# A change to a kernel

A Trainium2 kernel in raw Bass. Each change is traced through the code before it is run; then its result is given, and at the end why.

## The inputs

From the reference program:

~~~python
D_MODEL = 1024
BATCH = 1
SEQ = 256
DEPTH = 2
HEAD_DIM = 64
RET_HEADS = 4
RET_DK = 64
RET_DV = 128
DIL_HEADS = 4
SB_HEADS = 4
MIX_WIDTH = RET_HEADS * RET_DV + DIL_HEADS * HEAD_DIM + SB_HEADS * HEAD_DIM
IN_SIZES = (RET_HEADS * RET_DK, RET_HEADS * RET_DK, RET_HEADS * RET_DV, RET_HEADS * RET_DV,
            DIL_HEADS * HEAD_DIM, DIL_HEADS * HEAD_DIM, DIL_HEADS * HEAD_DIM,
            SB_HEADS * HEAD_DIM, SB_HEADS * HEAD_DIM, SB_HEADS * HEAD_DIM)
IN_WIDTH = sum(IN_SIZES)
D_FF = 2816
BLOCK = 128
RET_CHUNK = 128
WINDOWS = (128, 512, 2048)
DILATIONS = (1, 4, 16)
ROPE_THETA = 10000.0
ALPHA = (2.0 * DEPTH) ** 0.25
BETA = (8.0 * DEPTH) ** -0.25
LN_EPS = 1e-5
GN_EPS = 1e-6
FFN_RES = 0.5
N_MOD = 9
GRID_W = 64
CTX_LEN = 256
N_Q_HEADS = 8
N_KV_HEADS = 2
ATTN_WIDTH = N_Q_HEADS * HEAD_DIM
KV_WIDTH = N_KV_HEADS * HEAD_DIM
Q_BLOCK = 128
POOL_WINDOWS = (2, 4, 8, 16)
N_POOL_GROUPS = 4
POOL_GROUP_DIM = 128
CONV_WIDTH = D_MODEL
CONV_K = 3
def setup_inputs(seed=0):
    out = dict(first_inputs(seed))
    for name, value in second_inputs(seed + 1).items():
        if name != "x":
            out[name + "_2"] = value
    return out
def setup_inputs(seed=0):
    import zlib
    import numpy as np
    out = dict(_drawn_inputs(seed))
    spreads = {}
    factors = {'b_ada': 5.326,
     'ctx_2': 8.0,
     'c_ctx_2': 5.193,
     'b_mod_2': 8.0,
     'q_norm_g_2': 8.0,
     'k_norm_g_2': 8.0,
     'pool_scale_2': 8.0}
    for name, (base, spread) in spreads.items():
        noise = np.random.default_rng([zlib.crc32(name.encode()), seed]).standard_normal(out[name].shape)
        drawn = base * np.exp(spread * noise) if base else spread * noise
        out[name] = __import__('jax').numpy.asarray(drawn.astype(out[name].dtype))
    for name, factor in factors.items():
        out[name] = (out[name] * factor).astype(out[name].dtype)
    return out
~~~

## The kernel

This version passes the check below. Parts that the changes do not touch are left out, as marked.

~~~python
from contextlib import ExitStack
import numpy as np
import concourse.bass as bass
from concourse import mybir
F32 = mybir.dt.float32
R32 = mybir.dt.float32r
ALU = mybir.AluOpType
ACT = mybir.ActivationFunctionType
AX_X = mybir.AxisListType.X
P = 128
S = 256
TT = S // P
D = 1024
KC = D // P
# ... lines 15 to 45 left out
SLOTS = 12
# ... lines 47 to 52 left out
    def at(self, name, inst=0):
        return inst * len(self.names) + self.names.index(name) + 1
    def sig(self, name):
        assert self.names[self.next] == name, (self.names[self.next], name)
        self.next = (self.next + 1) % len(self.names)
        return self.s
# ... lines 59 to 95 left out
    pool = np.zeros((4, S, S))
    for g, w in enumerate((2, 4, 8, 16)):
        for q in range(S):
            lo, hi = max(q - w // 2, 0), min(q + w // 2, S)
            pool[g, lo:hi, q] += 1.0 / (hi - lo)
            pool[g, q, q] -= 1.0
    out["pool"] = pool.reshape(4, TT, P, S).transpose(2, 0, 1, 3).astype(np.float32)
    return out
CONSTS = ("ident", "ones", "later", "strict", "decay", "windows", "closed", "rope1")
CONSTS2 = ("pool", "w_grp", "rope2", "qk_gain", "p_scale", "w_router", "conv_w", "slot_no")
def build(nc, A, out):
    with ExitStack() as ctx:
        def sb(name, shape):
            return ctx.enter_context(nc.sbuf_tensor(name, shape, F32))
        def sem(name):
            return ctx.enter_context(nc.semaphore(name))
        def steps(name, names):
            return Steps(sem(name), names)
        ds = bass.ds
        ctx.enter_context(nc.allow_non_contiguous_dma(reason="modulation rows are read as columns"))
# ... lines 116 to 127 stand in the diff
        first_mod = [W_mod[:, 0, :], W_mod[:, 1, :]] + [W[:, s, :] for s in (6, 7, 3, 4, 5)] + [W_mod[:, 0, :]]
        gate_row = sb("gate_row", [P, D])
        gain_row = sb("gain_row", [P, D])
        att_0 = sb("att_0", [P, D])
        mod_acc = sb("mod_acc", [P, D])
        mod_bias = sb("mod_bias", [P, 256])
        mod_out = sb("mod_out", [P, 256])
        first_row = [mod_out, mod_acc[:, 0:256]]
        cond = sb("cond", [P, JOBS, KC])
        cond_now = sb("cond_now", [P, KC, 32])
        mix_bias = [mod_bias, cond_now[:, :, :].rearrange("p k n -> p (k n)")]
        mix_acc = [mod_acc, att_0, mod_acc, mod_acc, mod_acc]
        cvec = sb("cvec_sb", [P, 2, 3, KC])
        ctx_mod = cvec[:, 0, 0:2, :]
        shift_c = sb("shift_c", [P, KC])
        scale_c = sb("scale_c", [P, KC])
        u_scale = sb("u_scale", [P, KC])
        u_shift = sb("u_shift", [P, KC])
        gain_c = sb("gain_c", [P, KC])
        bias_c = sb("bias_c", [P, KC])
        inv = sb("inv", [P, TT])
        stats = sb("stats", [P, 8, 6])
        mv = sb("mv", [P, 8, 2])
        rstd = sb("rstd", [P, 8])
        neg_max = sb("neg_max", [P, 2, 4])
# ... lines 153 to 159 stand in the diff
            v = of[:, at:at + n]
            names = "abcd"[:len(shape)]
            if len(shape) > 1:
                v = v.rearrange(f"p ({' '.join(names)}) -> p {' '.join(names)}", **dict(zip(names[:-1], shape)))
            return v
        def carve(at, *shape):
            assert at + int(np.prod(shape)) <= SCR, (at, shape)
            return part(scr, at, *shape)
        silu_g = part(att_0, 0, 2, S)
        h_now = part(att_0, 512, 2, S)
        gu_hi = part(parts, 0, 2, 2, KC, P)
        gu_lo = part(parts, 4096, 2, 2, KC, P)
        d_hi = part(parts, 8192, 2, D)
        d_lo = part(parts, 10240, 2, D)
        u_hi = part(parts, 12288, KC, S)
        u_lo = part(parts, 14336, KC, S)
        h_hi = part(parts, 16384, 2, S)
        h_lo = part(parts, 16896, 2, S)
        proj = carve(0, TT, IN_W)
        kT = carve(6144, 6, S)
        att = [part(att_0, 0, 2, 3 * P), y_tok[:, :, 0:3 * P]]
# ... lines 181 to 184 left out
        proj2 = carve(0, TT, MIX2_W)
        ctx_kv = carve(2560, TT, 256)
        kT2 = carve(3072, 512)
        prob = carve(3584, 2, 512)
        probT = carve(4608, 2, 512)
        ctx_uT = carve(5632, KC, S)
        squares = carve(5632, TT, 12 * HD)
        pooledT = part(att_0, 0, 4, S)
        ctx_tok = part(qm[:, 4:12, :].rearrange("p a b -> p (a b)"), 0, TT, D)
        wm0, wm1 = W_mod[:, 0, :], W_mod[:, 1, :]
        pool_c = part(wm0, 0, 4, TT, S)
        bias_late = wm0[:, 0:D]
        w_grp = part(wm1, 0, 4, P)
        rope2 = part(wm1, 512, 2, TT, 32)
        qk_gain = part(wm1, 640, 2, HD)
        p_scale = wm1[:, 768:772]
        routeT = part(wm1, 800, 2, 32)
        slot_no = wm1[:, 880:1008]
        route = part(wm1, 1024, 4, S)
        w_router = part(mod_acc, 0, LAYERS, KC * EXPERTS)
# ... lines 205 to 214 stand in the diff
        e_h = carve(4608, S)
        e_hT = carve(4864, 2, P)
        spare = [wm0, part(qm[:, :, :].rearrange("p a b -> p (a b)"), 0, 2048), tmp[:, :, :].rearrange("p a b -> p (a b)"),
                 uT[:, :, :].rearrange("p a b -> p (a b)")]
        R = carve(5120, D)
        G_now = carve(6144, TT, P)
        GT = carve(6400, S)
        sel = carve(6656, TT, EXPERTS * CAP)
        s_const = sem("constants_loaded")
        s_cvec = sem("conditions_loaded")
        pe_cols = sem("first_columns_in_psum")
        s_const2 = sem("constants2_loaded")
        s_x = sem("x_loaded")
        landed = [sem(f"landed{s}") for s in range(SLOTS)]
        spare_landed = [sem(f"spare_landed{s}") for s in range(SPARE)]
        first_landed = [sem(f"first_mod_landed{c}") for c in range(8)]
        mod_landed = [sem(f"mod_landed{s}") for s in range(2)]
        mod_freed = [sem(f"mod_freed{s}") for s in range(2)]
        bias_landed = sem("mod_bias_landed")
# ... lines 234 to 245 left out
        u_low = sem("uT_low")
# ... lines 247 to 262 left out
        pn_x = sem("x_tok_tiles")
        s_ctx = sem("ctx_loaded")
        ctx_cols = sem("ctx_shift_scale_landed")
        qm_clean = sem("qm_zeroed_again")
        tr_pe = sem("turned_banks")
        tr_act = sem("uT_half_act")
        tr_dve = sem("uT_half_dve")
        s_out = sem("out_stored")
        m_pe = steps("mixer_pe", "p30 p31 p40 p41 p50 qk2 p51 qk3 p00 qk4 qk5 A0 p01 A1 B0 p10 C0 A2 B1 p11 C1 A3 B2 p20 C2 "
                     "qk0 qk1 B3 A4 C3 A5 C4 C5 p21 out".split())
        m_act = steps("mixer_act", "ev30 ev31 ev40 ev41 ev50 qk2 ev51 ev00 qk4 exp0 ev01 ln1 PT0 ev10 exp2 a1 ev11 PT2 ln3 "
                      "ev20 qk0 a3 gn_sqrt ev21 silu_g".split())
        m_dve = steps("mixer_dve", "rot1 qk3 qk5 max0 p0 na1 rot0 lk1 max2 s1 y0 am1 p2 y1 na3 lk3 y2 qk1 s3 r4 am3 r5 y3 "
                      "gn_var y".split())
        m2_pe = steps("mix2_pe", "c0 c1 p00 p01 p10 p11 p02 p12 kT q pool0 pool1 S0 S1 grp0 grp1 T0 S2".split()
                      + sum([([f"T{n + 1}"] if n < 15 else []) + [f"V{n}"] + ([f"S{n + 3}"] if n < 13 else [])
                             for n in range(16)], [])
                      + ["yT0", "yT1", "out"])
        m2_act = steps("mix2_act", "c0 c1 p00 p01 p10 p11 rms p02 p12 kT q e0 e1 grp0 grp1 PT0".split()
# ... lines 282 to 290 stand in the diff
        e_pe = steps("expert_pe", [f"k{k}" for k in range(KC)] + ["gT", "hT"] + [f"d{q}" for q in range(4)] + ["out"])
        e_act = steps("expert_act", ["silu", "hT", "R"])
        e_dve = steps("expert_dve", ["xG", "h", "gT", "R"])
        FFN_TILES = 2 * LAYERS * TILES
        MIXIN_S, MIXOUT_S = (7, 0, 6, 1, 2), (3, 4, 5, 8)
        STEPS = 2 * PAIRS + 1
        LAYER_FILLS = [STEPS + 1] * 3 + [STEPS] * 3 + [3] + [2] * 5
        fills = [LAYERS * n for n in LAYER_FILLS]
        before = {}
        for phase, slots_, units in (("in", MIXIN_S, 1), ("out", MIXOUT_S, 1), ("moe0", range(SLOTS), 2 * EXPERTS),
                                     ("cin", range(SLOTS), 1), ("cout", range(4), 1),
                                     ("moe1", range(SLOTS), 2 * EXPERTS)):
            for s in slots_:
                before[phase, s] = fills[s]
                fills[s] += units - (2 if phase.startswith("moe") and s < SPARE else 0)
        def slot_landed(phase, s):
            return 16 * before[phase, s] + 16 * (2 if phase.startswith("moe") else 1)
        def expert_landed(layer, s, e, first):
            return e * 32 + (slot_landed(f"moe{layer}", s) - (32 if s < SPARE and not first else 0))
        block = ctx.enter_context(nc.Block())
        @block.sync
        def _(sp):
# ... lines 313 to 342 left out
            def step_weights(l, k, parity, j, used, between=lambda: None):
# ... lines 344 to 346 left out
                for n in range(2):
                    src = A[names[n]][ds(l, 1), :, ds(j * STEP, STEP)]
                    sp.dma_start(part(W[:, b + n, :], 0, KC, STEP), src.rearrange("a (k p) n -> p (a k) n", p=P)
                                 ).then_inc(landed[b + n], 16)
# ... lines 351 to 353 left out
                sp.dma_start(part(W[:, b + 2, :], 0, 2, D), src.rearrange("a (k p) n -> p (a k) n", p=P)
                             ).then_inc(landed[b + 2], 16)
# ... lines 356 to 370 left out
            for l in range(LAYERS):
# ... lines 372 to 375 left out
                for u in range(MIX_USES):
# ... lines 377 to 379 left out
                    if u < 2:
                        sp.wait_ge(pn_x, l * 6 + 2)
# ... lines 382 to 386 left out
                    if u < MIX_IN_USES:
                        g, half = MIX_GROUPS[u // 2], u % 2
                        src = A["w_in"][ds(l, 1), 512 * half:512 * half + 512, 512 * g:512 * g + 512]
                        dst = part(W[:, s, :], 0, 4, 512)
                    else:
                        r0 = 256 * (u - MIX_IN_USES)
                        src = A["w_out"][ds(l, 1), r0:r0 + 256, :]
                        dst = part(W[:, s, :], 0, 2, D)
                    sp.dma_start(dst, src.rearrange("a (k p) n -> p (a k) n", p=P)).then_inc(landed[s], 16)
                ffn_stream(l, 1)
            sp.wait_ge(m_pe.s, m_pe.at("out", LAYERS - 1))
            for g in (2, 0, 1, 3, 4):
# ... lines 399 to 402 left out
                sp.dma_start(part(W[:, s, :], 0, KC, 256),
                             A["w_mix_in"][:, 256 * g:256 * g + 256].rearrange("(k p) n -> p k n", p=P)
                             ).then_inc(landed[s], 16)
            def rows_of(w, s, g):
                sp.dma_start(part(W[:, s, :], 0, 2, D), w[256 * g:256 * g + 256, :].rearrange("(k p) n -> p k n", p=P)
                             ).then_inc(landed[s], 16)
# ... lines 409 to 412 left out
            def expert_slot(layer, e, s, into=None, done=None):
                if s < KC:
                    to = W[:, s, :] if into is None else into
                    for n, w in enumerate((A["w_exp_gate"], A["w_exp_up"])):
                        sp.dma_start(to[:, D * n:D * n + D], w[layer, ds(e, 1), P * s:P * s + P, :]
                                     .rearrange("a p n -> p (a n)")).then_inc(landed[s] if done is None else done, 16)
                else:
                    r0 = 256 * (s - KC)
                    sp.dma_start(part(W[:, s, :], 0, 2, D), A["w_exp_down"][layer, ds(e, 1), r0:r0 + 256, :]
                                 .rearrange("a (k p) n -> p (a k) n", p=P)).then_inc(landed[s], 32)
            def slot_use(s):
                return f"k{s}" if s < KC else f"d{s - KC}"
            def expert_stream(layer, first_wait):
# ... lines 426 to 429 left out
                for s in range(SPARE):
                    if s == 2:
                        sp.wait_ge(pn_x, 2 * (6 + 2 * layer) + 4)
# ... lines 433 to 449 left out
            for u in range(12):
                sp.wait_ge(e_pe.s, e_pe.at(slot_use(u), EXPERTS - 1))
                c0 = D * (u % 3) + 256 * (u // 3)
                sp.dma_start(part(W[:, u, :], 0, KC, 256), A["w_conv_in"][:, c0:c0 + 256]
                             .rearrange("(k p) n -> p k n", p=P)).then_inc(landed[u], 16)
            for s in range(4):
                sp.wait_ge(cv_pe.s, cv_pe.at(f"f{2 * (s // 3) + 1}"))
                rows_of(A["w_conv_out"], s, s)
            free = {s: (cv_pe.s, cv_pe.at(f"f{2 * (s // 3) + 1}")) for s in range(4, SLOTS)}
            free |= {s: (cv_pe.s, cv_pe.at("out")) for s in range(4)}
            expert_stream(1, free)
            for t in range(TT):
                sp.wait_ge(pn_x, 2 + 2 * 9 + t + 1)
# ... lines 463 to 465 left out
        def _(pool):
# ... lines 467 to 480 left out
            def gate(s, row, need=None):
                if need is not None:
                    pool.wait_ge(mod_stored, need)
                pool.wait_ge(pn_x, s * 2 + 2)
# ... lines 485 to 505 left out
            pool.memset(qm[:, 0:6, :], 0.0).then_inc(zeroed, 1)
            pool.memset(qm[:, 6:12, :], 0.0).then_inc(zeroed, 1)
# ... lines 508 to 528 left out
            pool.memset(qm[:, 4:8, :], 0.0).then_inc(qm_clean, 1)
# ... lines 530 to 541 left out
        def _(pe):
            ident = K["ident"]
            def mod_quarter(job, done, c, bank=6, first=None):
# ... lines 545 to 553 left out
                for kk in range(2):
                    for q in range(4):
                        ins = pe.matmul(psum[32 * q:32 * q + 32, bank, 0:256], cond_now[:, 2 * c + kk, :],
                                        part(w, 0, 2, D)[:, kk, 256 * q:256 * q + 256],
                                        start=(c == 0 and kk == 0), stop=(c == 3 and kk == 1), skip_group_check=True)
                ins.then_inc(mod_freed[c % 2], 1)
            def mod_sum(job, bank=6, acc=mod_acc):
                pe.wait_ge(mod_freed[1], job * 2 + 2)
                pe.wait_ge(mod_taken, job)
                for q in range(4):
                    ins = pe.matmul(psum[32 * q:32 * q + 32, bank, 0:256], K["ones"][:, 0:32], acc[:, 256 * q:256 * q + 256],
                                    start=True, stop=True, skip_group_check=True)
# ... lines 566 to 575 left out
            def turn_tile(ready, t):
                pe.wait_ge(pn_x, ready)
# ... lines 578 to 582 left out
            def turn_tiles(first):
                for t in range(TT):
                    turn_tile(first + t, t)
# ... lines 586 to 590 left out
            def ffn(l, k):
                f0 = 1 + l * (2 * TILES) + k * TILES
                def gate_up(t, i=0):
# ... lines 594 to 596 left out
                    for g in range(2):
                        for n, (w, u) in enumerate(((gu_hi, u_hi), (gu_lo, u_hi), (gu_hi, u_lo))):
                            if t == 0 and g == 0 and n == 2:
                                pe.wait_ge(u_low, l * 2 + (k + 1))
# ... lines 601 to 605 left out
                def down(t, i=0):
                    pe.wait_ge(lo_d, f0 + i * 4 + (t + 1))
                    pe.wait_ge(dve_h, f0 + i * 4 + (t + 1))
                    for tt in range(TT):
                        for n, (h_, w) in enumerate(((h_hi, d_hi), (h_hi, d_lo), (h_lo, d_hi))):
                            for h in range(2):
                                ins = pe.matmul(psum[:, 2 * tt + h, :], h_[:, t % 2, P * tt:P * tt + P],
                                                w[:, t % 2, 512 * h:512 * h + 512], start=(t == 0 and n == 0),
                                                stop=(t == TILES - 1 and n == 2), skip_group_check=True)
# ... lines 615 to 628 left out
            def times_rows(src, slots, between=lambda: None):
                at = []
                for tt in range(TT):
                    for kc in range(KC):
                        if tt == 0 and kc % 2 == 0:
                            at.append(slots(kc // 2))
                        w = part(W[:, at[kc // 2], :], 0, 2, D)
                        for h in range(2):
                            ins = pe.matmul(psum[:, 2 * tt + h, :], src[:, kc, P * tt:P * tt + P],
                                            w[:, kc % 2, 512 * h:512 * h + 512], start=(kc == 0), stop=(kc == KC - 1),
                                            skip_group_check=True)
# ... lines 640 to 643 left out
            def mixer(l):
                def slot(u):
                    s = MIX_S[u]
                    n = STEPS // 2 + 2 if s < 3 else MIX_S[:u + 1].count(s)
                    pe.wait_ge(landed[s], (l * LAYER_FILLS[s] + n) * 16)
                    return s
                def project(g, t, bank):
                    for kc in range(KC):
                        u = 2 * MIX_GROUPS.index(g) + kc // 4
                        s = slot(u) if kc % 4 == 0 else MIX_S[u]
                        ins = pe.matmul(psum[:, bank, :], uT[:, kc, P * t:P * t + P],
                                        part(W[:, s, :], 0, 4, 512)[:, kc % 4, :], start=(kc == 0), stop=(kc == KC - 1))
# ... lines 656 to 665 left out
                def scores(b):
                    kind, hb = ATT[b]
                    for hh in range(2):
                        q, k_ = qm[:, NH * kind + 2 * hb + hh, :], kT[:, 2 * kind + hb, :]
# ... lines 670 to 677 left out
                def second(b):
# ... lines 679 to 685 left out
                    else:
                        pe.wait_ge(m_dve.s, m_dve.at(f"lk{b}", l))
                        for hh in range(2):
                            lk = stb_z[:, hh, :]
                            pe.matmul(bk[:, hh, 0:3 * P], K["later"][:, :], lk, start=True, stop=False, skip_group_check=True)
                            ins = pe.matmul(bk[:, hh, P:S], K["ones"][:, :], lk[:, S:3 * P], start=False, stop=True,
                                            skip_group_check=True)
# ... lines 693 to 774 left out
                times_rows(uT, lambda u: slot(MIX_IN_USES + u), lambda: row_sum(4)).then_inc(m_pe.sig("out"), 1)
# ... lines 776 to 785 left out
            for l in range(LAYERS):
                turn_tiles(6 * l + 1)
                turned(l * 4)
                ffn(l, 0)
                turn_tiles(6 * l + 3)
                turned(l * 4 + 1)
                mixer(l)
                turn_tiles(6 * l + 5)
# ... lines 794 to 797 left out
            def in_slot(phase, s):
                pe.wait_ge(landed[s], slot_landed(phase, s))
                return s
            for t in range(TT):
                turn_tile(13 + t, t)
                s = in_slot("in", MIXIN_S[2]) if t == 0 else MIXIN_S[2]
                if t == 0:
                    pe.wait_ge(pn_var, 11)
                for kc in range(KC):
                    ins = pe.matmul(psum[:, t, 0:256], ctx_uT[:, kc, P * t:P * t + P], part(W[:, s, :], 0, KC, 256)[:, kc, :],
# ... lines 808 to 810 left out
            for t, b in ((0, 0), (0, 1), (1, 0), (1, 1), (0, 2), (1, 2)):
                if t == 0 and b < 2:
                    pe.wait_ge(m2_act.s, m2_act.at(f"c{b}"))
                for n, g in enumerate(((0, 1), (2,), (3, 4))[b]):
                    s = in_slot("in", MIXIN_S[g]) if t == 0 else MIXIN_S[g]
                    for kc in range(KC):
                        ins = pe.matmul(psum[:, 3 * t + b, 256 * n:256 * n + 256], uT[:, kc, P * t:P * t + P],
                                        part(W[:, s, :], 0, KC, 256)[:, kc, :], start=(kc == 0), stop=(kc == KC - 1))
# ... lines 819 to 838 left out
            def qk2(n):
                h, t = n // 2, n % 2
                pe.matmul(psum[:, 4 + n % 2, :], qm[:, 2 * (h % 4) + h // 4, P * t:P * t + P], kT2[:, :],
# ... lines 842 to 879 left out
            times_rows(uT, lambda u: in_slot("out", MIXOUT_S[u])).then_inc(m2_pe.sig("out"), 1)
            def experts(layer):
                for t in range(TT):
                    for kc in range(KC):
                        ins = pe.matmul(psum[:, 4, EXPERTS * t:EXPERTS * t + EXPERTS], uT[:, kc, P * t:P * t + P],
# ... lines 885 to 890 left out
                pe.wait_ge(r_dve.s, r_dve.at("slot", layer))
# ... lines 892 to 903 left out
                def expert(e, first, extra=False):
                    E = e + EXPERTS * layer
                    pe.wait_ge(e_dve.s, e_dve.at("xG", E))
                    for kc in range(KC):
# ... lines 908 to 910 left out
                        else:
                            pe.wait_ge(landed[kc], expert_landed(layer, kc, e, first))
                            w = part(W[:, kc, :], 0, 2, 4, 256)
                        for q in range(4):
                            ins = pe.matmul(psum[32 * q:32 * q + 32, 4, :].rearrange("p (g n) -> p g n", g=2),
                                            xe_now[:, kc, :], w[:, :, q, :], start=(kc == 0), stop=(kc == KC - 1),
                                            skip_group_check=True)
# ... lines 918 to 934 left out
                    for c in range(KC):
                        s = KC + c // 2
                        if c % 2 == 0:
                            pe.wait_ge(landed[s], expert_landed(layer, s, e, first))
                        for q in range(4):
                            ins = pe.matmul(psum[32 * q:32 * q + 32, 6, 0:256], e_hT[:, c % 2, 32 * (c // 2):32 * (c // 2) + 32],
                                            part(W[:, s, :], 0, 2, D)[:, c % 2, 256 * q:256 * q + 256],
                                            start=(c == 0), stop=(c == KC - 1), skip_group_check=True)
                        if c % 2:
                            ins.then_inc(e_pe.sig(f"d{c // 2}"), 1)
                    pe.wait_ge(e_act.s, e_act.at("R", E))
                    pe.wait_ge(e_dve.s, e_dve.at("R", E))
                    if first:
                        pe.wait_ge(r_act.s, r_act.at("s6", layer))
                        pe.wait_ge(r_dve.s, r_dve.at("s7", layer))
                    for tt in range(TT):
                        for h in range(2):
                            ins = pe.matmul(psum[:, 2 * tt + h, :], GT[:, P * tt:P * tt + P], R[:, 512 * h:512 * h + 512],
                                            start=first, stop=True, skip_group_check=True)
                    ins.then_inc(e_pe.sig("out"), 1)
                expert(0, True)
                expert(1, False, True)
                with pe.Fori(2, EXPERTS) as e:
                    expert(e, False)
            turn_tiles(15)
            turned(10)
            experts(0)
            turn_tiles(17)
            turned(11)
# ... lines 964 to 977 stand in the diff
            turn_tiles(19)
            turned(12)
            experts(1)
        @block.scalar
        def _(act):
            copy = ACT.Identity
            def mod_row(job, row=mod_out):
                act.wait_ge(mod_taken, job + 1)
                act.dma_start(mod_rows[ds(job, 1), :].rearrange("a (h n) -> (a h) n", h=4), row[0:97:32, :]
                              ).then_inc(mod_stored, 16)
            def turn(inst):
                for b in range(2):
                    act.wait_ge(tr_pe, inst * 4 + (b + 1))
                    for q in range(2):
                        ins = act.activation(uT[:, 2 * b + q, :], psum[:, 4 + b, S * q:S * q + S], copy)
                ins.then_inc(tr_act, 1)
            def turn_tiles(inst, s, split=False):
                act.wait_ge(tr_pe, inst * 4 + 3)
                for kc in range(KC // 2):
                    src = psum[:, 6, P * kc:P * kc + P]
                    ins = act.activation(uT[:, kc, P:S], src, copy, bias=u_shift[:, kc:kc + 1], scale=u_scale[:, kc:kc + 1])
                if split:
                    act.drain()
                    ins = act.activation(u_hi[:, 0:4, :], uT[:, 0:4, :], copy)
                ins.then_inc(tr_act, 1)
            def turn_first(inst, s):
                act.wait_ge(cols_ready, s + 1)
                for kc in range(KC):
# ... lines 1006 to 1008 left out
                    ins = act.activation(uT[:, kc, 0:P], src, copy, bias=u_shift[:, kc:kc + 1], scale=u_scale[:, kc:kc + 1])
# ... lines 1010 to 1013 left out
            def norm_turn(s, inst, split=False):
                root(s - 1, 0)
                turn_first(inst, s)
                root(s - 1, 1)
                turn_tiles(inst, s, split)
# ... lines 1019 to 1022 left out
            def high_gate_up(l, k, t, i=0):
                f0 = 1 + l * (2 * TILES) + k * TILES
                b, n = weights(l, k, t, i)
                if t % 2 == 0:
                    act.wait_ge(landed[b], n)
                    act.wait_ge(landed[b + 1], n)
                act.wait_ge(pe_gu, f0 + i * 4 + (t - 1) if t else max(f0 - 1, 1))
                for g in range(2):
                    ins = act.activation(gu_hi[:, t % 2, g, :, :],
                                         part(W[:, b + g, :], 0, KC, STEP)[:, :, P * (t % 2):P * (t % 2) + P], copy)
                ins.then_inc(hi_gu, 1)
            def ffn(l, k, then=None):
                f0 = 1 + l * (2 * TILES) + k * TILES
                def high_down(t, i=0):
                    b, n = weights(l, k, t, i)
                    if t % 2 == 0:
                        act.wait_ge(landed[b + 2], n)
                    act.wait_ge(pe_down, f0 + i * 4 + (t - 1) if t else f0)
                    act.activation(d_hi[:, t % 2, :], part(W[:, b + 2, :], 0, 2, D)[:, t % 2, :], copy
# ... lines 1042 to 1062 left out
            def mixer(l):
                def evacuate(g, t, bank):
                    act.wait_ge(m_pe.s, m_pe.at(f"p{g}{t}", l))
                    act.activation(proj[:, t, 512 * g:512 * g + 512], psum[:, bank, :], copy).then_inc(m_act.sig(f"ev{g}{t}"), 1)
                def row_out(n):
                    mod_row(l * JOBS_LAYER + (FIRST_JOBS + PAIRS + n))
                def heads(g, bank):
# ... lines 1070 to 1072 left out
                    for hh in range(2):
                        rows_ = slice(64 * hh, 64 * hh + 64)
                        act.activation(qm[rows_, NH * kind + 2 * hb + hh, :], bk[rows_, 0:S], copy)
                    act.activation(kT[:, 2 * kind + hb, :], bk[:, S:2 * S], copy).then_inc(m_act.sig(f"qk{g}"), 1)
# ... lines 1077 to 1088 left out
                def p_turned(b):
                    act.wait_ge(m_pe.s, m_pe.at(f"B{b}", l))
                    act.activation(dil_pT, psum[:, 4 + 2 * (b % 2):6 + 2 * (b % 2), 0:3 * P], copy
# ... lines 1092 to 1134 left out
            for l in range(LAYERS):
                if l == 0:
                    turn_first(0, 0)
                    turn_tiles(0, 0, split=True)
                    for t in range(2):
                        high_gate_up(0, 0, t)
                else:
                    norm_turn(3, 4, split=True)
                ffn(l, 0)
                norm_turn(3 * l + 1, 4 * l + 1)
# ... lines 1145 to 1147 left out
                norm_turn(3 * l + 2, 4 * l + 3, split=True)
# ... lines 1149 to 1151 left out
            act.activation(ctx_mod[:, 1, :], ctx_mod[:, 1, :], copy, bias=K["ones"][:, 0:1])
            act.drain()
            for b in range(4):
# ... lines 1155 to 1157 left out
                for q in range(2):
                    kc = 2 * b + q
                    ins = act.activation(ctx_uT[:, kc, :], psum[:, 4 + b, S * q:S * q + S], copy, bias=ctx_mod[:, 0, kc:kc + 1],
# ... lines 1161 to 1164 left out
            turn_tiles(9, 6)
            for t in range(TT):
                act.wait_ge(m2_pe.s, m2_pe.at(f"c{t}"))
                act.activation(ctx_kv[:, t, :], psum[:, t, 0:256], copy).then_inc(m2_act.sig(f"c{t}"), 1)
            def columns_out(t, b):
                c, w = ((0, 512), (512, 256), (768, 512))[b]
                act.wait_ge(m2_pe.s, m2_pe.at(f"p{t}{b}"))
                act.activation(proj2[:, t, c:c + w], psum[:, 3 * t + b, 0:w], copy).then_inc(m2_act.sig(f"p{t}{b}"), 1)
# ... lines 1173 to 1180 left out
            act.activation(kT2[:, :], psum[:, 4, :], copy).then_inc(m2_act.sig("kT"), 1)
            act.wait_ge(m2_pe.s, m2_pe.at("q"))
            act.wait_ge(qm_clean, 1)
            for j in (2, 3):
                for g in range(2):
                    rows_ = slice(64 * g, 64 * g + 64)
                    ins = act.activation(qm[rows_, 2 * j + g, :], psum[rows_, 6, S * (j % 2):S * (j % 2) + S], copy)
# ... lines 1188 to 1193 left out
            for n in range(16):
                if n < 15:
                    exp2(n + 1)
                if n == 0:
                    for i in range(2):
                        act.wait_ge(m2_pe.s, m2_pe.at(f"grp{i}"))
                        for g in (2 * i, 2 * i + 1):
                            ins = act.activation(uT[:, 4 + g, :], psum[:, 2 + i, S * (g % 2):S * (g % 2) + S], copy, scale=p_scale[:, g:g + 1])
                        ins.then_inc(m2_act.sig(f"grp{i}"), 1)
                act.wait_ge(m2_pe.s, m2_pe.at(f"T{n}"))
                act.activation(probT[:, n % 2, :], psum[:, 6 + n % 2, :], copy).then_inc(m2_act.sig(f"PT{n}"), 1)
            act.wait_ge(m2_pe.s, m2_pe.at("yT0"))
            act.activation(uT[:, 0:2, :], part(psum[:, 4, :], 0, 2, S), copy).then_inc(m2_act.sig("yT0"), 1)
            def experts(layer):
# ... lines 1208 to 1212 left out
                for kc in (0, 2, 4, 6):
                    act.wait_ge(r_pe.s, r_pe.at(f"g{kc}", layer))
                    act.activation(xeT[:, kc, 0:P], psum[:, kc, 0:P], copy, bias=u_shift[:, kc:kc + 1], scale=u_scale[:, kc:kc + 1]
                                   ).then_inc(r_act.sig(f"g{kc}"), 1)
                def expert(e, first):
                    E = e + EXPERTS * layer
                    act.wait_ge(e_pe.s, e_pe.at("k7", E))
                    act.activation(e_silu[:, :], psum[:, 4, 0:256], ACT.Silu).then_inc(e_act.sig("silu"), 1)
                    if first:
                        for kc in (0, 2, 4, 6):
                            act.wait_ge(r_pe.s, r_pe.at(f"s{kc}", layer))
                            act.activation(xeT[:, kc, P:4 * P], psum[:, kc % 4, 0:3 * P], copy, bias=u_shift[:, kc:kc + 1],
                                           scale=u_scale[:, kc:kc + 1]).then_inc(r_act.sig(f"s{kc}"), 1)
                    act.wait_ge(e_pe.s, e_pe.at("hT", E))
                    act.activation(e_hT[:, :, :], part(psum[:, 5, :], 0, 4, P)[:, 0:2, :], copy).then_inc(e_act.sig("hT"), 1)
                    act.wait_ge(e_pe.s, e_pe.at("d3", E))
                    for q in range(2):
                        ins = act.activation(R[32 * q:32 * q + 32, 256 * q:256 * q + 256], psum[32 * q:32 * q + 32, 6, 0:256], copy)
                    ins.then_inc(e_act.sig("R"), 1)
                expert(0, True)
                with act.Fori(1, EXPERTS) as e:
# ... lines 1234 to 1241 stand in the diff
                bk = psum[:, 4 + 2 * (fb % 2), :]
                act.activation(conv_c[:, fb % 2, :], bk[:, S:2 * S], copy)
                act.activation(conv_b[:, fb % 2, :], bk[:, 0:S], copy).then_inc(cv_act.sig(f"f{fb}"), 1)
            norm_turn(9, 12)
            experts(1)
            for t in range(TT):
                root(9, t)
        @block.vector
        def _(dve):
            mul, add, sub = ALU.mult, ALU.add, ALU.subtract
            def mod_blocks(job, done, b0, b1, acc=mod_acc):
                for b in range(b0, b1):
                    c, kk = b // 2, b % 2
                    if b:
                        dve.drain()
                    if kk == 0 or b == b0:
                        dve.wait_ge(mod_landed[c % 2], job * 32 + 16 * (c // 2 + 1 - 2 * FIRST_JOBS))
                    w = part(W_mod[:, c % 2, :], 0, 2, D)[:, kk, :]
# ... lines 1260 to 1290 left out
            def turn(inst):
                for b in (2, 3):
                    dve.wait_ge(tr_pe, inst * 4 + (b + 1))
                    for q in range(2):
                        ins = dve.tensor_copy(uT[:, 2 * b + q, :], psum[:, 4 + b, S * q:S * q + S])
                ins.then_inc(tr_dve, 1)
            def turn_tiles(inst, split=False):
                dve.wait_ge(tr_pe, inst * 4 + 4)
                for kc in range(KC // 2, KC):
                    src = psum[:, 7, P * (kc % 4):P * (kc % 4) + P]
                    ins = dve.tensor_scalar(uT[:, kc, P:S], src, u_scale[:, kc:kc + 1], u_shift[:, kc:kc + 1], mul, add)
                if split:
                    dve.wait_ge(tr_first, 1 + UT_TURNS.index(inst))
                    dve.drain()
                    ins = dve.tensor_copy(u_hi[:, 4:8, :], uT[:, 4:8, :])
                ins.then_inc(tr_dve, 1)
                if split:
                    dve.drain()
                    for h in (1, 0):
                        if h == 0:
                            dve.wait_ge(tr_act, inst + 2)
                        ks = slice(4 * h, 4 * h + 4)
                        ins = dve.tensor_tensor(u_lo[:, ks, :], uT[:, ks, :], u_hi[:, ks, :].bitcast(F32), sub)
                    ins.then_inc(u_low, 1)
# ... lines 1315 to 1324 left out
            def norm(s, summed, alpha, res, eps, last=False):
# ... lines 1326 to 1345 left out
                def scaled(t):
                    dve.wait_ge(pn_sqrt, 2 * s + t + 1)
                    dve.reciprocal(inv[:, t:t + 1], rstd[:, t:t + 1])
                    if last:
                        dve.scalar_tensor_tensor(tmp[:, t, :], tmp[:, t, :], mv[:, t, 0:1], gain_row[:, :], sub, mul)
                        dve.drain()
                        dve.scalar_tensor_tensor(x_tok[:, t, :], tmp[:, t, :], inv[:, t:t + 1], bias_late[:, :], mul, add
                                                 ).then_inc(pn_x, 1)
                    else:
                        dve.drain()
                        dve.tensor_scalar(x_tok[:, t, :], tmp[:, t, :], mv[:, t, 0:1], inv[:, t:t + 1], sub, mul).then_inc(pn_x, 1)
# ... lines 1357 to 1362 left out
            def low_gate_up(l, k, t, i=0):
# ... lines 1364 to 1367 left out
                for g in range(2):
                    ins = dve.tensor_tensor(gu_lo[:, t % 2, g, :, :],
                                            part(W[:, b + g, :], 0, KC, STEP)[:, :, P * (t % 2):P * (t % 2) + P],
                                            gu_hi[:, t % 2, g, :, :].bitcast(F32), sub)
                ins.then_inc(lo_gu, 1)
            def ffn(l, k, then=None):
                f0 = 1 + l * (2 * TILES) + k * TILES
                s = 3 * l + 2 * k
                def low_down(t, i=0):
# ... lines 1377 to 1379 left out
                    dve.tensor_tensor(d_lo[:, t % 2, :], part(W[:, b + 2, :], 0, 2, D)[:, t % 2, :],
                                      d_hi[:, t % 2, :].bitcast(F32), sub).then_inc(lo_d, 1)
                def hidden(t, i=0):
# ... lines 1383 to 1390 left out
                    dve.tensor_tensor(lo, h_, hi.bitcast(F32), sub).then_inc(dve_h, 1)
# ... lines 1392 to 1414 left out
            def rotate(l, kind, table):
                for t in range(TT):
# ... lines 1417 to 1426 left out
                    dve.tensor_tensor(x4[:, :, 0, :], a4[:, :, 0, :], b4[:, :, 0, :], sub)
# ... lines 1428 to 1432 left out
            def mixer(l):
# ... lines 1434 to 1440 left out
                def heads(g, bank):
# ... lines 1442 to 1444 left out
                    for hh in range(2):
                        rows_ = slice(64 * hh, 64 * hh + 64)
                        dve.tensor_copy(qm[rows_, NH * kind + 2 * hb + hh, :], bk[rows_, 0:S])
# ... lines 1448 to 1488 left out
                def keeps(b):
                    dve.wait_ge(m_act.s, m_act.at(f"ln{b}", l))
                    dve.scalar_tensor_tensor(att[b % 2], stb_z, 0.0, stb_l, ALU.min, sub)
                    dve.drain()
                    dve.tensor_tensor(stb_z, att[b % 2], stb_z, sub)
# ... lines 1494 to 1558 left out
                for t in range(TT):
                    for h in range(NH):
                        n = NH * t + h
                        dve.tensor_scalar(y_tok[:, t, RDV * h:RDV * h + RDV], psum[:, t, RDV * h:RDV * h + RDV],
                                          mv[:, n, 0:1], rstd[:, n:n + 1], sub, mul)
# ... lines 1564 to 1581 left out
            dve.engine_nop().then_inc(pn_x, 2)
            dve.wait_ge(mod_stored, 16 * FIRST_JOBS)
            for l in range(LAYERS):
                s = 3 * l
                turn_tiles(4 * l, split=True)
# ... lines 1587 to 1592 left out
                turn_tiles(4 * l + 1)
# ... lines 1594 to 1601 left out
                turn_tiles(4 * l + 3, split=True)
# ... lines 1603 to 1607 left out
            turn_tiles(9)
# ... lines 1609 to 1631 left out
            for t in range(TT):
# ... lines 1633 to 1641 left out
                dve.tensor_tensor(x[:, :, :, 0], a[:, :, :, 0], b[:, :, :, 0], sub)
# ... lines 1643 to 1645 left out
            for j in (0, 1):
                for g in range(2):
                    rows_ = slice(64 * g, 64 * g + 64)
                    ins = dve.tensor_copy(qm[rows_, 2 * j + g, :], psum[rows_, 5, S * j:S * j + S])
# ... lines 1650 to 1667 left out
            dve.tensor_copy(uT[:, 2:4, :], part(psum[:, 5, :], 0, 2, S)).then_inc(m2_dve.sig("yT1"), 1)
# ... lines 1669 to 1671 left out
            def experts(layer):
# ... lines 1673 to 1697 left out
                dve.tensor_tensor(route[X, 3, :], route[X, 3, :], route[X, 1, :], mul).then_inc(r_dve.sig("slot"), 1)
# ... lines 1699 to 1720 left out
                    dve.wait_ge(e_pe.s, e_pe.at("gT", E))
                    dve.tensor_copy(GT[:, :], psum[:, 7, 0:S]).then_inc(e_dve.sig("gT"), 1)
                    if first:
                        for kc in (1, 3, 5, 7):
                            dve.wait_ge(r_pe.s, r_pe.at(f"s{kc}", layer))
                            dve.tensor_scalar(xeT[:, kc, P:4 * P], psum[:, kc % 4, 0:3 * P], u_scale[:, kc:kc + 1],
                                              u_shift[:, kc:kc + 1], mul, add).then_inc(r_dve.sig(f"s{kc}"), 1)
                        dve.wait_ge(r_act.s, r_act.at("s6", layer))
                        dve.drain()
                        times_gain(7 + 2 * layer)
                    dve.wait_ge(e_pe.s, e_pe.at("d3", E))
                    for q in (2, 3):
                        ins = dve.tensor_copy(R[32 * q:32 * q + 32, 256 * q:256 * q + 256], psum[32 * q:32 * q + 32, 6, 0:256])
                    ins.then_inc(e_dve.sig("R"), 1)
                expert(0, True)
                plus_bias(7 + 2 * layer)
                with dve.Fori(1, EXPERTS) as e:
                    expert(e, False)
            turn_tiles(10)
# ... lines 1740 to 1751 stand in the diff
                dve.tensor_scalar(conv_z[:, q, :], conv_s[:, q, 0:S], conv_w[:, fb, 0:1], None, mul)
                for j in (1, 2):
                    dve.drain()
                    dve.scalar_tensor_tensor(conv_z[:, q, :], conv_s[:, q, j:j + S], conv_w[:, fb, j:j + 1], conv_z[:, q, :], mul, add)
                dve.drain()
                dve.tensor_tensor(conv_yT[:, fb, :], conv_z[:, q, :], conv_b[:, q, :], mul).then_inc(cv_dve.sig(f"f{fb}"), 1)
            plus_bias(8)
            columns(9, (tr_act, 13))
            norm(8, ((acc_t0, 8), (cv_pe.s, cv_pe.at("out"))), ALPHA, None, NORM_EPS)
            turn_tiles(12)
            experts(1)
            norm(9, ((e_pe.s, e_pe.at("out", 2 * EXPERTS - 1)),) * 2, ALPHA, None, NORM_EPS, last=True)
def kernel(**inputs):
    import concourse.bacc as bacc
    from concourse.bass_utils import run_bass_kernel_spmd as run
    def cols(v):
        v = np.asarray(v)
        return np.ascontiguousarray(np.moveaxis(v.reshape(v.shape[:-1] + (KC, P)), -1, 0))
    g = {k: np.asarray(v) for k, v in inputs.items()}
# ... lines 1771 to 1799 left out
~~~

## The check

Each version is built for the chip and then run in the instruction-level simulator with its race detector on. The run must end, and the outputs must be finite and agree with the reference within bounds. A version can fail by a data race, a semaphore race, a deadlock, NaN or inf, wrong values, a read of memory that it has not written, or a refusal by the build. The simulator fills memory that was never written with NaN and refuses most reads of bytes that still belong to an earlier tile.

## Change 1, to the kernel above

~~~diff
--- before.py
+++ after.py
@@ -116,12 +116,15 @@
         mod_rows = nc.dram_tensor("mod_rows", [JOBS, D], F32, kind="Internal").ap()
         SCR = 7680
         with nc.sbuf_tensor("below_parts", [P, 8, 2048], F32):
-            with nc.sbuf_tensor("parts", [P, 17408], R32) as parts:
-                pass
+            with nc.sbuf_tensor("parts", [P, 19968], R32) as parts:
+                with nc.sbuf_tensor("below_rounded", [P, 2048], F32):
+                    with nc.sbuf_tensor("rounded", [P, 3, D], R32) as rounded:
+                        pass
         W = sb("W", [P, SLOTS, 2048])
         tmp = sb("tmp", [P, TT, D])
         scr = sb("scr", [P, SCR])
         W_mod = sb("W_mod", [P, 2, 2048])
+        qm = sb("qm", [P, 12, S])
         x_tok = sb("x_tok", [P, TT, D])
         uT = sb("uT", [P, KC, S])
         y_tok = tmp
@@ -153,7 +156,6 @@
         den = sb("den", [P, 16])
         key_max = sb("key_max", [P, 16])
         K = {n: sb("k_" + n, list(A[n].shape)) for n in CONSTS}
-        qm = sb("qm", [P, 12, S])
         psum = ctx.enter_context(nc.psum_tensor("psum", [P, 8, 512], F32))
         def part(of, at, *shape):
             n = int(np.prod(shape))
@@ -205,10 +207,14 @@
         conv_w = part(mod_acc, 256, KC, 3)
         top8 = mod_acc[:, 300:308]
         conv_s = carve(0, 2, S + 2)
-        conv_b = carve(600, 2, S)
-        conv_c = carve(1200, 2, S)
-        conv_z = carve(1800, 2, S)
-        conv_yT = carve(3000, KC, S)
+        conv_b = carve(516, 2, S)
+        conv_c = carve(1028, 2, S)
+        conv_z = part(att_0, 0, 2, S)
+        conv_yT = uT
+        conv_hi = [part(parts, at, KC, P) for at in (17920, 18944, 16896, 8192, 9216)]
+        conv_lo = [part(rounded[:, n, :], 0, KC, P) for n in range(3)]
+        def conv_weight(fb, n):
+            return part(W[:, 3 * (fb // 2) + n, :], 0, KC, 2 * P)[:, :, P * (fb % 2):P * (fb % 2) + P]
         xeT = carve(0, KC, EXPERTS * CAP)
         xe_now = carve(4096, KC, CAP)
         e_silu = carve(4352, S)
@@ -282,9 +288,11 @@
                        + sum([([f"e{n + 1}"] if n < 15 else []) + [f"PT{n}"] for n in range(1, 16)], []) + ["yT0"])
         m2_dve = steps("mix2_dve", ["sq", "rope", "q", "pool0", "pool1"] + [f"max{n}" for n in range(16)]
                        + ["y", "yT1"])
-        cv_pe = steps("conv_pe", [f"f{fb}" for fb in range(KC)] + ["out"])
+        cv_pe = steps("conv_pe", sum([[f"f{fb}a", f"f{fb}"] for fb in range(KC)], []) + ["out"])
         cv_act = steps("conv_act", [f"f{fb}" for fb in range(KC)])
         cv_dve = steps("conv_dve", [f"f{fb}" for fb in range(KC)])
+        conv_high = sem("conv_weights_high")
+        conv_low = sem("conv_weights_low")
         r_pe = steps("router_pe", ["logits", "affT", "slotT"] + [f"g{k}" for k in range(KC)] + [f"s{k}" for k in range(KC)])
         r_act = steps("router_act", ["exp"] + [f"{a}{k}" for a in "gs" for k in (0, 2, 4, 6)])
         r_dve = steps("router_dve", ["max", "aff", "slot", "sel"] + [f"{a}{k}" for a in "gs" for k in (1, 3, 5, 7)])
@@ -964,14 +972,23 @@
             for fb in range(KC):
                 if fb >= 2:
                     pe.wait_ge(cv_dve.s, cv_dve.at(f"f{fb - 2}"))
-                for n in range(3):
-                    s = 3 * (fb // 2) + n
-                    if fb % 2 == 0:
-                        in_slot("cin", s)
+                for n, p in ([(n, p) for p in range(3) for n in range(3)] if fb == 0 else
+                             [(n, p) for n in range(3) for p in range(3)]):
+                    at = 3 * fb + n
+                    if p == 0:
+                        pe.wait_ge(conv_high, at + 1)
+                    if p == 1 and at == 0:
+                        pe.wait_ge(u_low, 5)
+                    if p == 2:
+                        pe.wait_ge(conv_low, at + 1)
+                    w = conv_lo[n] if p == 2 else conv_hi[at % 5]
+                    u = u_lo if p == 1 else u_hi
                     o = psum[:, 4 + 2 * (fb % 2) + n // 2, S * (n % 2):S * (n % 2) + S]
                     for kc in range(KC):
-                        ins = pe.matmul(o, part(W[:, s, :], 0, KC, 256)[:, kc, P * (fb % 2):P * (fb % 2) + P], uT[:, kc, :],
-                                        start=(kc == 0), stop=(kc == KC - 1))
+                        ins = pe.matmul(o, w[:, kc, :], u[:, kc, :], start=(n != 1 and p == 0 and kc == 0),
+                                        stop=(p == 2 and kc == KC - 1), skip_group_check=True)
+                    if (n, p) == (0, 2):
+                        ins.then_inc(cv_pe.sig(f"f{fb}a"), 1)
                 ins.then_inc(cv_pe.sig(f"f{fb}"), 1)
             pe.wait_ge(cv_dve.s, cv_dve.at("f7"))
             times_rows(conv_yT, lambda u: in_slot("cout", u)).then_inc(cv_pe.sig("out"), 1)
@@ -1234,8 +1251,23 @@
                     expert(e, False)
             norm_turn(7, 10)
             experts(0)
-            norm_turn(8, 11)
+            def conv_rounded(fb, n):
+                at = 3 * fb + n
+                if fb % 2 == 0:
+                    s = 3 * (fb // 2) + n
+                    act.wait_ge(landed[s], slot_landed("cin", s))
+                if at == 3:
+                    act.wait_ge(pn_x, 18)
+                if at >= 5:
+                    act.wait_ge(cv_pe.s, cv_pe.at(f"f{(at - 5) // 3}a" if (at - 5) % 3 == 0 else f"f{(at - 5) // 3}"))
+                act.activation(conv_hi[at % 5], conv_weight(fb, n), copy).then_inc(conv_high, 1)
+            for n in range(3):
+                conv_rounded(0, n)
+            norm_turn(8, 11, split=True)
             for fb in range(KC):
+                if fb < KC - 1:
+                    for n in range(3):
+                        conv_rounded(fb + 1, n)
                 act.wait_ge(cv_pe.s, cv_pe.at(f"f{fb}"))
                 if fb >= 2:
                     act.wait_ge(cv_dve.s, cv_dve.at(f"f{fb - 2}"))
@@ -1740,12 +1772,23 @@
             experts(0)
             columns(8)
             norm(7, ((e_pe.s, e_pe.at("out", EXPERTS - 1)),) * 2, ALPHA, None, NORM_EPS)
-            turn_tiles(11)
+            def conv_rest(fb, n):
+                dve.wait_ge(conv_high, 3 * fb + n + 1)
+                if fb:
+                    dve.wait_ge(cv_pe.s, cv_pe.at(f"f{fb - 1}" if n else f"f{fb - 1}a"))
+                dve.tensor_tensor(conv_lo[n], conv_weight(fb, n), conv_hi[(3 * fb + n) % 5].bitcast(F32), sub
+                                  ).then_inc(conv_low, 1)
+            turn_tiles(11, split=True)
+            for n in range(3):
+                conv_rest(0, n)
             times_gain(8)
             dve.memset(conv_s[:, :, 0:S + 2:S + 1], 0.0)
             dve.drain()
             for fb in range(KC):
                 q = fb % 2
+                if fb < KC - 1:
+                    for n in range(3):
+                        conv_rest(fb + 1, n)
                 dve.wait_ge(cv_act.s, cv_act.at(f"f{fb}"))
                 dve.tensor_tensor(conv_s[:, q, 1:S + 1], conv_c[:, q, :], psum[:, 5 + 2 * q, 0:S], mul)
                 dve.drain()
~~~

### Trace

1. Hunks in order.
- Allocation: `parts` grows to 19968, `below_rounded` and `rounded` [P,3,D] are new, and `qm` moves to just after `W_mod`.
- Views: `conv_b` and `conv_c` move, `conv_z` goes to `att_0`, `conv_yT` becomes `uT`; five `conv_hi` and three `conv_lo` buffers appear.
- Semaphores: `cv_pe` gains the `f{fb}a` names; `conv_high` and `conv_low` are new.
- PE: three products per weight tile in banks 4 to 7.
- ACT: `conv_rounded`, and the split turn 11.
- DVE: `conv_rest`, and the split turn 11.

2. Addresses, in words per partition from the base of `W`. `W` is 0..24576, `tmp` ..26624, `scr` ..34304, `W_mod` ..38400, `qm` 38400..41472. `parts` starts at 16384 and ends at 36352, exactly the end of `wm0`. `below_rounded` covers 36352..38400, so `rounded` is 38400..41472, exactly `qm`. No total grows: the temporary tensors lie under the permanent ones.

3. `conv_hi` offsets 17920 and 18944 are the two halves of `wm0`; 16896 is scr 6656..7680; 8192 and 9216 are `tmp[:,0]` and `tmp[:,1]`. `u_hi` is scr 2048..4096 and `u_lo` is scr 4096..6144. `conv_s` 0..516, `conv_b` 516..1028 and `conv_c` 1028..1540 are disjoint from all of them.

4. Does an early rounding overwrite expert data? `conv_rounded(0,2)` writes scr 6656..7680, which is `sel`. ACT reaches it after `act.wait_ge(e_pe.s, e_pe.at("d3", E))` for expert 15, and PE's last reads of `sel`, the `s{kc}` matmuls of expert 0, come before that `d3`. `wm0` held expert 1's spare weights, consumed long before. Tiles 3 and 4 go to `tmp`: norm s ends at pn_x 2s+4, so the 18 in `act.wait_ge(pn_x, 18)` is norm 7 finished.

5. The split writes `u_hi` over `xeT`. ACT does so after its `tr_pe` wait for turn 11. PE turned the second of those token tiles only after pn_x reached 18, and norm 7 had waited for `e_pe` "out" of the last expert. `u_lo`, over `R` and `xe_now`, is written by DVE itself after that norm. No reader is left.

6. Split counts. Splits occur at turns 0, 3, 4 and 7, so `u_low` reads 4 and turn 11 makes it 5, which is PE's value. `tr_act` is awaited at inst+2 = 13, the number that `columns(9, (tr_act, 13))` already uses. `UT_TURNS` is not printed; `turn_first` takes no split flag, which suits a list of all normal turns, but that cannot be settled here. `turned(11)` stands before the products, and both turn signals now hang on the last `u_hi` writes.

7. PSUM bits. For fb=0 the order is p=0 for n=0,1,2, then p=1, then p=2. n=0 starts bank 4 and clears its bits; n=1 has no start and writes columns 256..512, whose bits are clear, so it overwrites. n=2 starts bank 5. Later passes add. For fb=3, n=0 opens bank 6 and completes all three passes, then n=1 finds its own columns clear, and n=2 opens bank 7. The Trainium skill's PSUM page says one start clears the whole bank in the written quadrants and that a write without it overwrites where the bit is clear, so n=1 never needs a start. Nothing restarts a bank midway.

8. Bank reuse: PE fb waits for `cv_dve f{fb-2}`, which follows `cv_act f{fb-2}`. While ACT and DVE drain one pair, PE writes the other.

9. Reuse of `conv_hi`. at=5 takes buffer 0 and waits for `f0a`; at fb=0 that increment is on (0,2), after (0,0) and (0,1). at=6 and 7 wait for `f0`; at=8 waits for `f1a`; at=23 frees tile 18 with `f6a`. Could DVE still read the old high part? PE's p=2 waited `conv_low, at + 1`, which follows DVE's subtraction, so the PE signal covers both readers.

10. Reuse of `conv_lo`: `conv_rest(fb,0)` waits for `f{fb-1}a`, the others for `f{fb-1}`. `conv_lo[0]` is read only at (0,2), where the `a` signal sits.

11. Deadlock trial. ACT rounds tiles 0..2 and turns; DVE turns and forms lows 0..2; PE runs fb=0. ACT rounds 3 and 4, then 5 after `f0a`. DVE makes low 3 after `f0a`, lows 4 and 5 after `f0`, then waits `cv_act f0`, which needs only `f0`. Trip fb=1: ACT at=8 needs `f1a`, which needs high 4 and low 4, both made. DVE `conv_rest(2,1)` needs `f1`, which needs lows up to 6, already issued. Trip 6 has the same shape: `f7` needs `cv_dve f5`, completed before DVE's trip 6. At fb=7 no further rounding occurs. No cycle.

12. W slots: `rows_of` refills slots 0..2 after `f1`. That count implies PE waited `conv_low` 6, and ACT had read before DVE. Slot 3 follows `f3`. ACT now takes the removed PE landing wait with the same count; DVE inherits it through `conv_high`.

13. `conv_yT = uT`: PE reads only `u_hi` and `u_lo`. ACT's reading of `uT` precedes `cv_act f0`; DVE's `u_lo` reads precede its own first write. `uT` is rewritten at turn 12, after "out". `conv_z` in `att_0` is touched only by DVE here.

14. Riskiest place: `expert_stream(1, free)` also fills spare[0]=`wm0` and spare[1]=`qm`, now live until `f7`. The printed `if s == 2` wait at pn_x 20 covers `tmp` and later, not the first two. SP has waited only for `f3` before the call. Four unprinted lines stand between the `def` and that loop. The map `free` gives slots 9..11 the wait `f7`; if those slots are filled first, the spares come after `f7`, when every conv tile is consumed. For layer 0, too, `qm` and `wm0` need waits from somewhere before the spare loop. This remains open; no printed line shows a race.

15. Operands: ACT and DVE write float32r in SBUF as for `gu_hi` and `gu_lo`; the products take float32r on both sides, 128 by 256 columns. Dropping only low times low keeps the accuracy.

16. Weighing: the counts, aliases, bits and queue order traced above close on printed lines, but for `UT_TURNS` (step 6) and the order of the spare loads (step 14). The riskiest access is the spare load into `wm0` and `qm`; the `f7` entry of `free` would order it, though its place is unprinted. The forecast is a pass, with a data race there as the main alternative.

Verdict before the run: it passes the check (chance of passing: 75 in 100).

### Result

The version passed the check. It also gave the right result on a Trainium2 chip.

## Why change 1 passed

A near version read memory that it had not written, or went out of bounds:

~~~text
RuntimeError: Attempt to read data for sbuf tensor low_slots (id: 6) accessed memory that's potentially conflicting with
  - W (line 109, 
~~~

From that version to this one (the hunks that bear on the fault; 2 others are left out):

~~~diff
--- before.py
+++ after.py
@@ -116,11 +116,14 @@
         mod_rows = nc.dram_tensor("mod_rows", [JOBS, D], F32, kind="Internal").ap()
         SCR = 7680
-        with nc.sbuf_tensor("low_slots", [P, 8, 2048], R32) as low_slots:
+        with nc.sbuf_tensor("below_parts", [P, 8, 2048], F32):
             with nc.sbuf_tensor("parts", [P, 19968], R32) as parts:
-                pass
+                with nc.sbuf_tensor("below_rounded", [P, 2048], F32):
+                    with nc.sbuf_tensor("rounded", [P, 3, D], R32) as rounded:
+                        pass
         W = sb("W", [P, SLOTS, 2048])
         tmp = sb("tmp", [P, TT, D])
         scr = sb("scr", [P, SCR])
         W_mod = sb("W_mod", [P, 2, 2048])
+        qm = sb("qm", [P, 12, S])
         x_tok = sb("x_tok", [P, TT, D])
         uT = sb("uT", [P, KC, S])
@@ -210,9 +212,8 @@
         conv_z = part(att_0, 0, 2, S)
         conv_yT = uT
-        conv_hi = [part(parts, at, KC, P) for at in (17920, 18944, 16384, 8192, 9216)]
+        conv_hi = [part(parts, at, KC, P) for at in (17920, 18944, 16896, 8192, 9216)]
+        conv_lo = [part(rounded[:, n, :], 0, KC, P) for n in range(3)]
         def conv_weight(fb, n):
-            s = 3 * (fb // 2) + n
-            slot = low_slots[:, s, :] if s < 8 else parts[:, 2048 * (s - 8):2048 * (s - 7)]
-            return part(slot, 0, KC, 2 * P)[:, :, P * (fb % 2):P * (fb % 2) + P]
+            return part(W[:, 3 * (fb // 2) + n, :], 0, KC, 2 * P)[:, :, P * (fb % 2):P * (fb % 2) + P]
         xeT = carve(0, KC, EXPERTS * CAP)
         xe_now = carve(4096, KC, CAP)
@@ -1260,5 +1261,5 @@
                 if at >= 5:
                     act.wait_ge(cv_pe.s, cv_pe.at(f"f{(at - 5) // 3}a" if (at - 5) % 3 == 0 else f"f{(at - 5) // 3}"))
-                act.activation(conv_hi[at % 5], conv_weight(fb, n).bitcast(F32), copy).then_inc(conv_high, 1)
+                act.activation(conv_hi[at % 5], conv_weight(fb, n), copy).then_inc(conv_high, 1)
             for n in range(3):
                 conv_rounded(0, n)
@@ -1774,17 +1775,17 @@
             def conv_rest(fb, n):
                 dve.wait_ge(conv_high, 3 * fb + n + 1)
-                dve.tensor_tensor(conv_weight(fb, n), conv_weight(fb, n).bitcast(F32), conv_hi[(3 * fb + n) % 5].bitcast(F32), sub
+                if fb:
+                    dve.wait_ge(cv_pe.s, cv_pe.at(f"f{fb - 1}" if n else f"f{fb - 1}a"))
+                dve.tensor_tensor(conv_lo[n], conv_weight(fb, n), conv_hi[(3 * fb + n) % 5].bitcast(F32), sub
                                   ).then_inc(conv_low, 1)
             turn_tiles(11, split=True)
             for n in range(3):
                 conv_rest(0, n)
+            times_gain(8)
             dve.memset(conv_s[:, :, 0:S + 2:S + 1], 0.0)
-            for n in range(3):
-                conv_rest(1, n)
-            times_gain(8)
             dve.drain()
             for fb in range(KC):
                 q = fb % 2
-                if 1 <= fb < KC - 1:
+                if fb < KC - 1:
                     for n in range(3):
                         conv_rest(fb + 1, n)
~~~

The easiest break is the name under which the weights are read. SP loads slots through `W`: `sp.dma_start(part(W[:, u, :], 0, KC, 256)`. The line that keeps it right is `return part(W[:, 3 * (fb // 2) + n, :], 0, KC, 2 * P)`, so ACT and DVE read the bytes under the name that wrote them.

The float32r bytes have their own tensors. ACT writes `conv_hi` in `parts`, DVE writes `conv_lo` in `rounded`, and PE reads both under those names.

The near version built `conv_weight` from `low_slots` for s < 8 and from `parts` above. Its message names a read of `low_slots` in conflict with `W`. The instruction is not printed; it is likely ACT's first `conv_weight(fb, n).bitcast(F32)`, since that read comes before DVE writes anything there. The rule comes from the message and the stated check: most reads, under an alias, of bytes that still belong to another tensor are refused. The Trainium skill does not say this.

With the subtraction no longer in place, `conv_lo` needs its own reuse wait, `cv_pe.at(f"f{fb - 1}" if n else f"f{fb - 1}a")`, and space under `qm`, which now starts at word 38400, where `rounded` starts.

The trace in hindsight. The forecast was right. Steps 2 and 6 to 12 carry it: recounted, `rounded` is 38400..41472, `u_low` reaches 5, at=5 waits for `f0a`, and at=23 for `f6a`. The gap is that no step asks under which name `conv_weight` is read, which is what stopped the near version; step 12 treats only the refill order and the landing count of the slots. Step 6 left `UT_TURNS` open and step 14 left the order of the spare loads into `wm0` and `qm` open, both on left-out lines. The pass shows that the detector found no race there in this run; the correct chip result agrees but does not prove the order.

To carry over. When a change lays a tensor of another dtype over a DMA-loaded buffer, check for each read that the bytes were last written under that same tensor name; read the loaded data through the loader's name and give the rounded parts their own tensors, with their own reuse waits.
